# A change to a kernel

A Trainium2 kernel in raw Bass. Each change is traced through the code before it is run; then its result is given, and at the end why.

## The inputs

From the reference program:

~~~python
D_MODEL = 1024
BATCH = 1
SEQ = 512
DEPTH = 2
GRID_W = 64
NA_HEADS = 4
NA_HEAD_DIM = 64
NA_KH = 8
NA_KW = 16
NA_QB = 16
MLA_HEADS = 4
MLA_Q_LORA = 256
MLA_KV_LORA = 128
MLA_NOPE = 64
MLA_ROPE = 32
MLA_V = 64
GQA_HEADS = 8
GQA_KV_HEADS = 2
GQA_HEAD_DIM = 64
N_BRANCHES = 3
FFN_HIDDEN = -(-8 * D_MODEL // (3 * 256)) * 256
Q_BLOCK = 128
ROPE_THETA = 10000.0
AXIAL_THETA = 10000.0
NORM_EPS = 1e-6
N_MOD = 6
DEPTH_2 = 1
CHUNK = 64
EPS = 1e-6
D_A = D_MODEL
CONV_A = 3
D_B = D_MODEL
LRU_HEADS = 16
LRU_BW = D_B // LRU_HEADS
CONV_B = 4
LRU_C = 8.0
D_C = D_MODEL
RWKV_HEAD = 64
RWKV_HEADS = D_C // RWKV_HEAD
R_W = 64
R_A = 64
R_V = 32
R_G = 128
LNX_EPS = RWKV_HEAD * 1e-5
D_FF = 4 * D_MODEL
N_BRANCH = 3
COLS_A = 3 * D_A
COLS_B = 2 * D_B
COLS_GATE = N_BRANCH * D_MODEL
COLS_C = 3 * D_C + R_W + R_A + R_G
N_IN = COLS_A + COLS_B + COLS_GATE + COLS_C
_drawn_inputs = setup_inputs
def setup_inputs(seed=0):
    out = dict(first_inputs(seed))
    for name, value in second_inputs(seed + 1).items():
        if name != "x":
            out[name + "_2"] = value
    return out
def setup_inputs(seed=0):
    import zlib
    import numpy as np
    out = dict(_drawn_inputs(seed))
    spreads = {}
    factors = {'norm_mix_g': 5.019,
     'na_rpb': 4.078,
     'mla_q_norm_g': 8.0,
     'mla_kv_norm_g': 7.279,
     'gqa_q_norm_g': 8.0,
     'gqa_k_norm_g': 8.0,
     'merge_b_2': 8.0,
     'lru_conv_b_2': 8.0,
     'lru_ba_2': 172.362,
     'lru_bi_2': 64.0,
     'rwkv_w2_2': 8.0,
     'rwkv_a0_2': 5.005,
     'rwkv_a2_2': 4.858,
     'rwkv_lnx_g_2': 4.56,
     'rwkv_lnx_b_2': 33.58}
    for name, (base, spread) in spreads.items():
        noise = np.random.default_rng([zlib.crc32(name.encode()), seed]).standard_normal(out[name].shape)
        drawn = base * np.exp(spread * noise) if base else spread * noise
        out[name] = __import__('jax').numpy.asarray(drawn.astype(out[name].dtype))
    for name, factor in factors.items():
        out[name] = (out[name] * factor).astype(out[name].dtype)
    return out
~~~

## The kernel

This version passes the check below. Parts that the changes do not touch are left out, as marked.

~~~python
from contextlib import ExitStack, contextmanager
import numpy as np
import concourse.bass as bass
from concourse import mybir
ALU = mybir.AluOpType
ACT = mybir.ActivationFunctionType
AX_X = mybir.AxisListType.X
F32 = mybir.dt.float32
F32R = mybir.dt.float32r
P = 128
S = 512
D = 1024
KD = D // P
DEPTH = 2
GRID = 64
SKEW = 127 + GRID - 1
FFN = 2816
KF = FFN // P
# ... lines 19 to 25 stand in the diff
T_M, T_SMALL = 12, 4
T_OUT2 = T_B2 + 2 + T_M * KD
T_MLP = T_OUT2 + KD
T_USED = T_MLP + 64
T_TOTAL = -(-T_USED // RING) * RING
FILL_IN = (14, 8, 10, 15, 6, 7, 9, 11, 12, 13)
IN_ORDER = (4, 5, 0, 1, 2, 3) + FILL_IN
NA, GQA, MLA, STEPS_ATT = 0, 8, 24, 32
FIRST = 6
def att_products():
    prods, slots = [], []
    def slot(tile, col=0, cols=1024):
        slots.append((tile, col, cols))
    def add(kind, n, steps, last=True):
        prods.append((kind, n, steps, len(slots) - 1, last))
    def gate(kind, g, m):
        slot(T_MERGE + 4 * m + g)
# ... lines 43 to 50 left out
    for m in range(KD):
        if m < len(small):
            kind, tile, col, cols, steps = small[m]
# ... lines 54 to 69 left out
PRODS, SLOTS = att_products()
PIDX = {(kind, n): p for p, (kind, n, _, _, _) in enumerate(PRODS)}
# ... lines 72 to 74 left out
def fills(s):
    return (4, 3, 3) if s < GQA else (3, 2, 1) if s < MLA - 1 else (2, 1, 1) if s < MLA else (5, 3, 4)
def ends():
    out, at = [], []
# ... lines 79 to 82 left out
    done = 0
# ... lines 84 to 92 left out
COMPACT = {10: (0, 2), 6: (8, 1), 7: (8, 1), 11: (12, 2), 12: (20, 2), 13: (28, 2)}
ROOT_OF = {14: 1, 8: 2, 10: 3, 6: 3, 7: 3, 11: 4, 12: 4, 13: 4}
ROOT_LAST = {14, 8, 7, 13}
R_LAYER = 6
TURNS = ((0, 0, 4), (1, 1, 5), (2, 2, 15), (3, 0, 8), (4, 1, 16))
TURN_AT = {4: (2,), 20: (3, 4)}
PARTS = sum(not last for *_, last in PRODS)
G_OUT = len(SLOTS)
G_GU, G_DOWN = G_OUT + KD, G_OUT + KD + 2 * KF
G_LAYER = G_DOWN + 3 * KD
G_B2 = DEPTH * G_LAYER
G_OUT2 = G_B2 + 2 + T_M * KD
G_MLP = G_OUT2 + KD
G_USED = G_MLP + 64
P_OUT = len(PRODS)
P_GU = P_OUT + KD
P_DOWN = P_GU + 2 * KF
P_LAYER = P_DOWN + KD
P_B2 = DEPTH * P_LAYER
# ... lines 112 to 117 stand in the diff
    l, n = divmod(g, G_LAYER)
    if n >= G_OUT:
        return T_LAYER * l + T_OUT + n - G_OUT, 0, 1024
    tile, col, cols = SLOTS[n]
    return T_LAYER * l + tile, col, cols
C_BANK, C_UNIT = 6, 2
CH = 4
RATE = 0.6065306597126334
LNX_EPS = 64e-5
LEVELS = 6
(W_MUK, W_MUV, W_MUR, W_W0, W_A0, W_KK, W_KA, W_RK, W_LG, W_LB, W_CB, W_CW, W_BA, W_BI, W_AP, W_CA, W_MB
# ... lines 129 to 131 left out
W_X = 34
# ... lines 133 to 136 left out
RW_BANK = {"LT": 2, "L": 4, "GB": 6, "MT": 2, "GK": 4, "X": 2, "T": 4, "TT": 6}
ACC, SC, PT, OB, SUM = 0, 2, 4, 6, 7
SH_M, SC_M, G_M, SH_F, SC_F, G_F = (KD * i for i in range(NMOD))
V_MIX, V_FFN, V_CQ, V_CKV, V_GQ, V_GK, V_LAYER = 0, 8, 16, 18, 19, 20, 21
HALF_SWAP = list(range(16, 32)) + list(range(16))
class Count:
    def __init__(self, const=0, terms=()):
        self.const, self.terms = const, tuple(terms)
    def __add__(self, n):
        return Count(self.const + n, self.terms)
    def __sub__(self, n):
        return self + -n
    def at(self, var, coef):
        return Count(self.const, self.terms + ((var, coef),))
    def half(self):
        assert all(c % 2 == 0 for _, c in self.terms)
        return Count(self.const // 2, ((v, c // 2) for v, c in self.terms))
    def mod(self, n):
        assert all(c % n == 0 for _, c in self.terms)
        return self.const % n
    def value(self):
        out = self.const
        for v, c in self.terms:
            out = v * c + out
        return out
class Steps:
    def __init__(self, eng, sem, per_loop, passed):
        self.passed = passed
        self.eng, self.sem, self.at, self.per_loop = eng, sem, Count(0), per_loop
    def __call__(self, ins):
        ins.then_inc(self.sem, 1)
        self.at = self.at + 1
    def sync(self):
        self.eng.wait_ge(self.sem, self.at.value())
    @contextmanager
    def loop(self, name, n, start=0):
        per = self.per_loop.get(name, 0)
        self.eng.sem_inc(self.passed, 1)
        with self.eng.Fori(start, n) as i:
            before = self.at
            self.at = Count(before.const - start * per, before.terms).at(i, per)
            base = self.at.const
            yield i
# ... lines 180 to 186 stand in the diff
    return mm(out, w_lo, r_hi, start=False, stop=last)
def build(nc, x, c, weights, ada_b, vec1, rpb, vec2_in, vecx_in, tables1, out):
    dram_bias = nc.dram_tensor("bias_rows", (DEPTH * 4 * 15, 127), F32, kind="Internal")
    dram_toeplitz = nc.dram_tensor("bias_toeplitz", (DEPTH * 4, GRID, 15, SKEW), F32, kind="Internal")
    with ExitStack() as ctx:
        def sb(name, shape, dt=F32, into=None):
            return (into or ctx).enter_context(nc.sbuf_tensor(name, shape, dt))
        def sem(name):
            return ctx.enter_context(nc.semaphore(name))
        ps = ctx.enter_context(nc.psum_tensor("ps", [P, 8, S], F32))
        xT = sb("xT", [P, KD, S])
        hR = sb("hR", [P, 2, KD, S], F32R)
        raw = sb("raw", [P, RING, 1024])
        wR = sb("wR", [P, RING, 2, 1024], F32R)
        ident = sb("ident", [P, P])
        ones = sb("ones", [P, P])
        blk = sb("blk", [P, P])
        epsb = sb("epsb", [P, 4])
        sq = sb("sq", [P, 2, S])
        work = sb("work", [P, 4, S])
        vecx = sb("vecx", [P, W_X])
        lm = sb("lm", [P, NMOD * KD])
        gs = sb("gs", [P, 2, KD])
        rt, rs, tmp, hf = (work[:, i, :] for i in range(4))
        region = ExitStack()
        with region:
            mod = sb("mod", [P, DEPTH * NMOD * KD], into=region)
            adab = sb("adab", [P, DEPTH * NMOD * KD], into=region)
            vl = sb("vl", [P, DEPTH * V_LAYER], into=region)
            lvec = sb("lv", [P, V_LAYER], into=region)
# ... lines 217 to 222 stand in the diff
                    pj = sb("pj", [P, 17, S], into=r2)
                    vt = sb("vt", [P, 3, 4, P], into=r2)
# ... lines 225 to 231 stand in the diff
                    rinv = sb("rinv", [P, 4], into=r2)
                    rq = sb("rq", [P, 36], into=r2)
                    with ExitStack() as r3:
                        bias = sb("bias", [P, 4, 14, GRID], into=r3)
                    with ExitStack() as r3:
                        mgacc = sb("mgacc", [P, KD, S], into=r3)
                with ExitStack() as r2:
                    mg = sb("mg", [P, 2, KD, S], F32R, into=r2)
            with ExitStack() as r:
                act_f = sb("act_f", [P, 2, KF, S], F32R, into=r)
# ... lines 242 to 250 stand in the diff
            with ExitStack() as r2:
                vec2 = sb("vec2", [P, KD, W_M], into=r2)
                half2 = sb("half2", [P, KD, W_M], into=r2)
                lev = sb("lev", [P, LEVELS + 4, P], into=r2)
                k1 = sb("k1", [P, KD], into=r2)
                sp = sb("sp", [P, 8, KD], into=r2)
                xaR = sb("xaR", [P, 2, S], F32R, into=r2)
                xgR = sb("xgR", [P, 2, S], F32R, into=r2)
                uR = sb("uR", [P, 2, S], F32R, into=r2)
                shf = sb("shf", [P, 2, S + 4], into=r2)
                kB, vB, rB, aB, gB, kkB, bnB, yB = (sb(n, [P, S], into=r2) for n in
                                                          ("kB", "vB", "rB", "aB", "gB", "kkB", "bnB", "yB"))
                dB, e1, e2 = (sb(n, [P, CH, P + 1], into=r2) for n in ("dB", "e1", "e2"))
                msum = dB[:].rearrange("p a n -> p (a n)")[:, 0:S]
                mid = sb("mid", [P, CH], into=r2)
                sg2 = sb("sg2", [P, 3, S], into=r2)
                mats = {n: sb("rw_" + n, [P, 2, CH, P], into=r2) for n in ("LT", "T", "TT", "X", "MT", "GB", "GK")}
# ... lines 268 to 281 left out
        s_in = sem("s_in")
        s_rows = sem("s_rows")
        s_pad = sem("s_pad")
        s_bias = sem("s_bias")
        raw_ready = [sem(f"raw_ready{i}") for i in range(RING)]
        hi_ready = [sem(f"hi_ready{i}") for i in range(RING)]
        tile_ready = sem("tile_ready")
        tile_used = sem("tile_used")
        ada_used = sem("ada_used")
        cs_tanh = sem("cs_tanh")
        s_c = sem("s_c")
        bank_free = [sem("bank_free0"), sem("bank_free1")]
# ... lines 294 to 301 left out
        scores_ready, max_ready, probs_ready = sem("scores_ready"), sem("max_ready"), sem("probs_ready")
        pv_done, o_used = sem("pv_done"), sem("o_used")
        ot_ready, ot_used = sem("ot_ready"), sem("ot_used")
        mg_ready = sem("mg_ready")
        up_tanh = sem("up_tanh")
        act_ready = sem("act_ready")
        vec_done, act_done = sem("vec_done"), sem("act_done")
        fin_ready = sem("fin_ready")
        acc_ready = sem("acc_ready")
        s_out = sem("s_out")
# ... lines 312 to 359 stand in the diff
            A = nc.scalar.activation
            done = Steps(act, act_done, {}, passed)
            act.wait_ge(s_pad, 1)
            act.dma_start(rows[:, 48:79], rpb).then_inc(s_rows, 16)
# ... lines 364 to 376 stand in the diff
            def root(q, r, width, eps=0):
                act.wait_ge(sq_used, (q + (1 + C_UNIT)).value())
                act.wait_ge(root_used, (r + 1).value())
                A(rt, ps[:, SUM, :], ACT.Sqrt, bias=epsb[:, eps:eps + 1], scale=1.0 / width).then_inc(root_ready, 1)
            def norm(q, r, p):
                for k in range(KD):
                    evacuated(act, p + k)
                    square(xT[:, k, :], q + k)
                root(q + (KD - 1), r, D)
            act.wait_ge(s_pad, 2)
            act.wait_ge(vec_done, 3)
# ... lines 388 to 397 stand in the diff
                        act.wait_ge(tile_used, TI + slot + 1)
                    else:
                        act.wait_ge(part_ready, PARTS * l + sum(not x[4] for x in PRODS[:p + 1]))
                def turn(j):
                    _, tile, _ = TURNS[j]
                    act.wait_ge(vt_turned, 5 * l + j + 1)
                    if 64 * l + 16 * (j // 3) > 0:
                        act.wait_ge(pv_done, 64 * l + 16 * (j // 3))
                    A(vt[:, tile].rearrange("p a n -> p (a n)"), ps[:, PT + j % 2, :], ACT.Copy).then_inc(vt_copied, 1)
                def evacuate(p):
                    kind, n = PRODS[p][:2]
                    bank = ACC + (PR + p) % 2
                    src, freed = ps[:, bank, :], bank_free[(PR + p) % 2]
# ... lines 411 to 413 left out
                    if kind == "in":
                        if n in NORMS:
                            square(src, Count(Q + KD + NORMS[n]))
                        gain = {10: V_GQ, 11: V_GQ, 12: V_GQ, 13: V_GQ, 6: V_CQ, 7: V_CQ + 1}.get(n)
                        scale = 0.125 if n in (0, 1) else 1.0 if gain is None else lvec[:, gain:gain + 1]
                        A(pj[:, n, :], src, ACT.Copy, scale=scale).then_inc(freed, 1)
                    elif kind == "q":
                        A(pj[0:96, n, :], ps[0:96, bank, :], ACT.Copy).then_inc(freed, 1)
                    elif kind == "k":
                        A(pj[0:64, 4 + n, :], ps[0:64, bank, :], ACT.Copy).then_inc(freed, 1)
                    elif kind == "v":
                        A(pj[:, (8, 16)[n], :], src, ACT.Copy).then_inc(freed, 1)
                    else:
# ... lines 427 to 430 left out
                        A(sg[:, j % 2, :], src, ACT.Tanh, scale=0.5).then_inc(freed, 1)
                def roots(t):
# ... lines 433 to 436 left out
                    act.wait_ge(sq_used, q + 1 + C_UNIT)
                    act.wait_ge(root_used, r + 1)
                    if t == 7:
                        A(rt[:, 0:8], ps[:, SUM, 0:8], ACT.Sqrt, bias=epsb[:, 0:1], scale=1.0 / 64)
                        A(rt[:, 8:12], ps[:, SUM, 8:12], ACT.Sqrt, bias=epsb[:, 0:1], scale=1.0 / 256).then_inc(root_ready, 1)
                    else:
                        A(rt[:, 12:36], ps[:, SUM, 12:36], ACT.Sqrt, bias=epsb[:, 0:1], scale=1.0 / 64).then_inc(root_ready, 1)
# ... lines 444 to 447 left out
                for s in range(STEPS_ATT + 1):
                    U = 64 * l + 2 * s
                    if s > 0:
                        for h in range(2):
# ... lines 452 to 454 left out
                            A(pT[:, h].rearrange("p a n -> p (a n)"), ps[:, PT + h, :], ACT.Copy).then_inc(p_copied, 1)
                    if s == STEPS_ATT:
                        break
                    for h in range(2):
# ... lines 459 to 463 left out
                        scale = (1.0 if s < GQA else
                                 rq[:, (0, 12, 20, 28)[(s - GQA) // 4] + 2 * b + h:][:, 0:1] if s < MLA else rq[:, 8 + b:9 + b])
                        n = 2 * (s % 2) + h
                        A(prob[:, h, :], ps[:, SC + h, :], ACT.Exp, bias=nmax[:, h:h + 1], scale=scale,
                          accum_out=rsum[:, n:n + 1]).then_inc(probs_ready, 1)
# ... lines 469 to 479 left out
                with done.loop("gu", KF // 2) as i:
                    for j in range(2):
                        act.wait_ge(act_ready, Count(j - 2 + C_UNIT + 1 + KF * l).at(i, 2).value())
                        act.wait_ge(tile_used, Count(TI + G_GU + 2 * j + 1).at(i, 4).value())
                        A(tg[:, j, :], ps[:, ACC, :], ACT.Tanh, scale=0.5).then_inc(up_tanh, 1)
# ... lines 485 to 490 left out
            for dst, src in ((vec2, vec2_in), (lev, tables1["levels"])):
                act.dma_start(dst[:], src).then_inc(s_in2, 16)
            act.wait_ge(sp_abs, 1)
            A(sp[:, 1, :], sp[:, 0, :], ACT.Exp, scale=-1.0).then_inc(sp_exp, 1)
            act.wait_ge(sp_w, 1)
            A(sp[:, 3, :], sp[:, 2, :], ACT.Ln).then_inc(sp_ln, 1)
            def bank_to(dst, p, t=None, func=ACT.Copy, **kw):
                if t is not None:
                    act.wait_ge(tile_used, (t + 1).value())
                A(dst, ps[:, ACC + p.mod(2), :], func, **kw).then_inc(bank_free[p.mod(2)], 1)
# ... lines 501 to 503 left out
            A(kB[0:64, :], kB[0:64, :], ACT.Tanh).then_inc(xw_tanh, 1)
            act.wait_ge(xw_ready, 2)
            A(vB[:], vB[:], ACT.Tanh, scale=0.5).then_inc(xw_tanh, 1)
            act.wait_ge(xin_ready, 2)
            act.wait_ge(vec2_ready, 1)
            with done.loop("m", KD) as m:
                Pm, Tm = Count(P_B2 + 2).at(m, P_M), Count(G_B2 + 2).at(m, T_M)
                PARTS0 = PARTS * DEPTH
                def part(n):
# ... lines 513 to 530 left out
                A(e1[:], dB[:], ACT.Exp, scale=-1.0).then_inc(e_ready, 1)
                A(e2[:], dB[:], ACT.Exp).then_inc(e_ready, 1)
# ... lines 533 to 536 left out
                A(sg2[:, 2, :], sg2[:, 0, :], ACT.Exp).then_inc(lru_ex, 1)
                A(yB[:], sg2[:, 0, :], ACT.Tanh, scale=-1.0).then_inc(lru_ex, 1)
                bank_to(msum, Pm + 9, Tm + 5)
                act.wait_ge(lq_ready, Count(1).at(m, 1).value())
                A(yB[:], yB[:], ACT.Sqrt).then_inc(lmul_ready, 1)
# ... lines 542 to 546 left out
                for j, dst in enumerate((vtok, btok, ktok)):
                    act.wait_ge(tok_psum, Count(j + 1).at(m, 3).value())
                    A(dst.rearrange("p a n -> p (a n)"), ps[:, 6 + j % 2, :], ACT.Copy).then_inc(tok_ready, 1)
                for c_ in range(CH):
                    for h in range(2):
                        act.wait_ge(u_psum, Count(2 * c_ + h + 1).at(m, 8).value())
                        A(us[:, h, :], ps[:, 2 + h, 0:64], ACT.Copy).then_inc(u_sb, 1)
                    for h in range(2):
                        act.wait_ge(sa_psum, Count(2 * c_ + h + 1).at(m, 8).value())
                        A(sas[:, h, :], ps[:, 4 + h, 0:64], ACT.Copy).then_inc(sa_sb, 1)
                act.wait_ge(y_psum, Count(1).at(m, 1).value())
                A(yB[:], ps[:, 6, :], ACT.Copy).then_inc(y_sb, 1)
# ... lines 559 to 573 left out
        def _(pe):
# ... lines 575 to 584 left out
            def product(t, p, r_hi, r_lo, h_from=None):
                slot, bank = need_tile(t), claim(p)
# ... lines 587 to 608 left out
            def steps_of(t, p, ks, r_hi, r_lo, signal, col=0, width=P, h_from=None):
                slot, bank = need_tile(Count(t)), claim(Count(p))
# ... lines 611 to 623 left out
            for l in range(DEPTH):
                Q, R, PR, TI = 24 * l, R_LAYER * l, P_LAYER * l, G_LAYER * l
# ... lines 626 to 630 left out
                def dense(first, end):
                    for p in range(first, end):
                        kind, n, _, slot, last = PRODS[p]
# ... lines 634 to 638 left out
                        elif kind == "q":
                            pe.wait_ge(lat_ready, 3 * l + 3)
                            slot_, bank = need_tile(Count(t)), claim(Count(PR + p))
                            for k in range(2):
                                col = k * 192 + (n % 2) * 96
# ... lines 644 to 648 left out
                        elif kind == "k":
                            slot_, bank = need_tile(Count(t)), claim(Count(PR + p))
                            col = 64 * (n % 2)
# ... lines 652 to 663 left out
                def turn(j):
                    _, _, tile = TURNS[j]
                    evacuated(pe, Count(PR + {4: 0, 5: 1, 15: PIDX["in", 15], 8: PIDX["v", 0], 16: PIDX["v", 1]}[tile]))
                    before = 64 * l + {0: 0, 1: 0, 2: 8, 3: 40, 4: 40}[j]
# ... lines 668 to 672 left out
                def sum_tile(t):
# ... lines 674 to 676 left out
                    src = sq[:, q.mod(2), :]
# ... lines 678 to 680 left out
                    col, n = COMPACT[t]
                    if t == 6:
                        return
                    for b in range(4):
                        out, cols = ps[:, SUM, col + n * b:col + n * b + n], slice(b * P, (b + 1) * P)
# ... lines 686 to 737 left out
                def fill(n):
# ... lines 739 to 768 left out
                for u in range(KD):
                    slot, bank = need_tile(Count(TI + G_OUT + u)), claim(Count(PR + P_OUT + u))
# ... lines 771 to 775 left out
                    mm.then_inc(tile_used, 1)
                sum_of_sums(Count(Q + 16), Count(R + 5), Count(2 * l + 1))
                pe.sem_inc(passed, 1)
# ... lines 779 to 781 left out
                pe.wait_ge(act_ready, KF + C_UNIT + KF * l)
                for u in range(KD):
                    bank = claim(Count(PR + P_DOWN + u))
                    for t in range(3):
                        slot = need_tile(Count(TI + G_DOWN + 3 * u + t))
                        for k in range(8 * t, min(8 * t + 8, KF)):
                            col = (k - 8 * t) * P
                            mm = three_passes(MM, ps[:, bank, :], weight(slot, 0, col), weight(slot, 1, col),
                                              act_f[:, 0, k, :], act_f[:, 1, k, :], k == 0, k == KF - 1)
                        mm.then_inc(tile_used, 1)
# ... lines 792 to 797 left out
            pe.sem_inc(passed, 1)
            with pe.Fori(0, KD) as m:
# ... lines 800 to 802 left out
                slot = need_tile(Tm + T_SMALL)
                for j, (lo_, hi_, col, src) in enumerate(((0, 64, 0, xaR), (64, P, 0, xaR), (0, P, 1, xgR), (0, P, 2, uR), (0, P, 3, uR))):
# ... lines 805 to 809 left out
                    mm.then_inc(part_ready if j < 4 else tile_used, 1)
# ... lines 811 to 817 left out
                for kind, h, lv in RW:
# ... lines 819 to 829 left out
                    for cc in range(CH):
                        cols = slice(cc * P, (cc + 1) * P)
# ... lines 832 to 848 left out
                for cc in range(CH):
                    n = 2 * cc
                    old, cols = state[:, cc % 2, :], slice(cc * P, (cc + 1) * P)
# ... lines 852 to 873 left out
                MM(ps[:, 3, :], blk[:], bnB[:], start=True, stop=True).then_inc(bn_sum, 1)
                product(Tm + 10, Pm + 14, h_hi, h_lo)
                pe.wait_ge(y_sb, Count(1).at(m, 1).value())
                MM(ps[:, 2, :], blk[:], yB[:], start=True, stop=True).then_inc(mean_ready, 1)
# ... lines 878 to 884 left out
            for hh in range(2):
                pe.sem_inc(passed, 1)
                with pe.Fori(0, 4) as i:
# ... lines 888 to 890 left out
                pe.wait_ge(mlp_ready, 16 + C_UNIT + 16 * hh)
                for u in range(KD):
                        bank = claim(Count(P_MLP + 24 * hh + 16 + u))
                        for t in range(2):
                            slot = need_tile(Count(G_MLP + 32 * hh + 16 + 2 * u + t))
                            for k in range(8):
                                mm = three_passes(MM, ps[:, bank, :], weight(slot, 0, k * P), weight(slot, 1, k * P),
                                                  mlpR[:, 0, 8 * t + k, :], mlpR[:, 1, 8 * t + k, :], t + k == 0, t * 8 + k == 15)
                            mm.then_inc(tile_used, 1)
            sum_of_sums(Count(Q1 + KD), Count(R1 + 1), Count(2 * DEPTH + 2))
        @block.vector
        def _(dve):
            V = nc.vector
            v = Steps(dve, vec_done, STEPS, passed)
            for b in range(2):
# ... lines 906 to 912 stand in the diff
            v(V.memset(ones[:], 1.0))
            for j, e in enumerate((EPS, 0.0, LNX_EPS)):
                ins = V.memset(epsb[:, j:j + 1], e)
                if j < 2:
                    v(ins)
# ... lines 918 to 941 stand in the diff
                dve.wait_ge(root_used, (r + 2).value())
            def split(hi, lo, full, signal, n=1):
                v(V.tensor_copy(hi, full))
                v.sync()
                V.tensor_tensor(lo, full, hi, ALU.subtract).then_inc(signal, n)
            def norm(r, H, scale, shift):
                take_root(r)
                for k in range(KD):
                    full, add = (tmp, hf)[k % 2], lm[:, shift + k:shift + k + 1]
                    if k >= 2:
                        dve.wait_ge(h_ready, (H + (k - 1)).value())
                    v(V.scalar_tensor_tensor(full, xT[:, k, :], gs[:, scale, k:k + 1], rs, ALU.mult, ALU.mult))
# ... lines 954 to 956 left out
                    V.scalar_tensor_tensor(hR[:, 1, k, :], full, add, hR[:, 0, k, :], ALU.add, ALU.subtract).then_inc(h_ready, 1)
            def residual(t, p, m, gate):
                dve.wait_ge(tile_used, (t + 1).value())
                xm = xT[:, m, :]
                V.scalar_tensor_tensor(xm, ps[:, ACC + p.mod(2), :], lm[:, m + gate:m + gate + 1], xm, ALU.mult, ALU.add
                                       ).then_inc(bank_free[p.mod(2)], 1)
            def add_square(q, k):
                dve.wait_ge(sq_ready, (q + (k + 1)).value())
                if k == 1:
                    V.tensor_tensor(tmp, sq[:, q.mod(2), :], sq[:, (q + 1).mod(2), :], ALU.add).then_inc(sq_used, 2)
                elif k > 1:
                    ins = V.tensor_tensor(tmp, sq[:, (q + k).mod(2), :], tmp, ALU.add)
                    ins.then_inc(sq_used, 1)
                if k:
                    dve.wait_ge(sq_used, (q + (k + 1 + C_UNIT)).value())
                if k == KD - 2:
                    dve.sem_inc(acc_ready, 1)
# ... lines 974 to 985 stand in the diff
                v(V.tensor_tensor(bv, bv, colmask[:].unsqueeze(1).broadcast_to([P, 56, GRID]), ALU.add))
                v.sync()
                def ended(p):
                    dve.wait_ge(tile_used, TI + PRODS[p][3] + 1)
                def post(p):
                    kind, m = PRODS[p][:2]
                    gate = GATES.index((GATE_OF[kind], m))
                    evacuated(dve, Count(PR + PIDX[GATE_OF[kind], m]))
                    ended(p)
                    b = (PR + p) % 2
                    if kind == "na":
                        V.scalar_tensor_tensor(mgacc[:, m, :], sg[:, gate % 2, :], 1.0, ps[:, ACC + b, :], ALU.add, ALU.mult
                                               ).then_inc(bank_free[b], 1)
                        return
                    V.scalar_tensor_tensor(tmp, sg[:, gate % 2, :], 1.0, ps[:, ACC + b, :], ALU.add, ALU.mult
                                           ).then_inc(bank_free[b], 1)
                    evacuated(dve, Count(PR + p))
                    if kind == "gqa":
                        v(V.tensor_tensor(mgacc[:, m, :], mgacc[:, m, :], tmp, ALU.add))
# ... lines 1005 to 1010 left out
                    V.scalar_tensor_tensor(mg[:, 1, m, :], tmp, 0.5, mg[:, 0, m, :], ALU.mult, ALU.subtract).then_inc(mg_ready, 1)
                    dve.wait_ge(mg_ready, KD * l + m + 2)
                def rope(t):
                    evacuated(dve, Count(PR + PIDX["in", t]))
                    dve.sem_inc(passed, 1)
# ... lines 1016 to 1020 left out
                    V.tensor_tensor(pj[:, t, :], pj[:, t, :], hf, ALU.add).then_inc(rope_ready, 1)
# ... lines 1022 to 1035 left out
                def q_root(r, at, end, factors):
                    dve.wait_ge(root_ready, R + r + 1)
                    V.reciprocal(rq[:, at:end], rt[:, at:end]).then_inc(root_used, 1)
# ... lines 1039 to 1042 left out
                def kr_rope():
                    evacuated(dve, Count(PR + PIDX["in", 9]))
                    dve.sem_inc(passed, 1)
# ... lines 1046 to 1055 left out
                def q_rope(h):
                    evacuated(dve, Count(PR + PIDX["q", h]))
                    q1 = pj[64:96, h, :]
                    dve.sem_inc(passed, 1)
# ... lines 1060 to 1097 left out
                def maxima(s):
                    b = s % 4
                    for h in range(2):
                        u, src = 64 * l + 2 * s + h, ps[:, SC + h, :]
                        dve.wait_ge(scores_ready, u + 1)
                        if s < GQA:
                            bb = bias[:, 2 * (s // 4) + h, 6 - 2 * b:14 - 2 * b, :].rearrange("p j n -> p (j n)")
                            dve.sem_inc(passed, 1)
# ... lines 1106 to 1108 left out
                        else:
                            scale = (rq[:, (0, 12, 20, 28)[(s - GQA) // 4] + 2 * b + h:][:, 0:1] if s < MLA else rq[:, 8 + b:9 + b])
                            v(V.tensor_reduce(top[:, h:h + 1], src, AX_X, ALU.max, negate=True))
                            v.sync()
                            V.tensor_scalar(nmax[:, h:h + 1], top[:, h:h + 1], scale, None, ALU.mult).then_inc(max_ready, 1)
                def outputs(s):
# ... lines 1115 to 1121 left out
                    tile = s // 4 if s < GQA else 4 + (s - GQA) // 4 if s < MLA else 2 + (s - MLA) // 4
                    if s == GQA + 12:
                        ended(PIDX["v", 1])
                    dve.wait_ge(ot_ready, 32 * l + s + 1)
                    hi, lo = (oT[:, part, tile, (s % 4) * P:(s % 4 + 1) * P] for part in (0, 1))
                    v(V.tensor_copy(hi, ps[:, OB, P:2 * P]))
                    v.sync()
                    V.tensor_tensor(lo, ps[:, OB, P:2 * P], hi, ALU.subtract).then_inc(ot_used, 1)
                for s in range(STEPS_ATT):
                    maxima(s)
                    for p, early in ENDS[s]:
                        if early and PRODS[p][0] in GATE_OF:
                            post(p)
                    between(s)
# ... lines 1136 to 1141 stand in the diff
                outputs(STEPS_ATT - 1)
# ... lines 1143 to 1148 stand in the diff
                        add_square(Count(Q + 16), u - 1)
                for k in range(KD):
# ... lines 1151 to 1168 stand in the diff
                        add_square(Count(Q + 24), u - 1)
                for k in range(KD):
                    evacuated(dve, Count(PR + P_DOWN + k))
            Q0, R0, H0 = 24 * DEPTH + KD, R_LAYER * DEPTH + 1, 2 * KD * DEPTH
            TT, TS, STT = V.tensor_tensor, V.tensor_scalar, V.scalar_tensor_tensor
            dve.sem_inc(m_done, 1)
            dve.sem_inc(shifted, 2)
            dve.sem_inc(mlp_ready, C_UNIT)
            v(V.tensor_copy(gs[:, 0, :], vecx[:, X_N1:X_N1 + KD]))
            v(V.tensor_copy(gs[:, 1, :], vecx[:, X_N2:X_N2 + KD]))
            v(V.memset(lm[:, 0:KD], 0.0))
            v.sync()
            take_root(Count(R0 - 1))
            for k in range(KD):
                STT(xT[:, k, :], xT[:, k, :], vecx[:, X_F1 + k:X_F1 + k + 1], rs, ALU.mult, ALU.mult).then_inc(xf_ready, 1)
# ... lines 1184 to 1193 left out
            V.tensor_scalar(sp[:, 2, :], sp[:, 1, :], 1.0, None, ALU.add).then_inc(sp_w, 1)
# ... lines 1195 to 1212 left out
            def shift(dst, j, mu, signal, count):
                v(TT(tmp, shf[:, j, 2:S + 2], shf[:, j, 3:S + 3], ALU.subtract))
                v.sync()
                STT(dst, tmp, mu, shf[:, j, 3:S + 3], ALU.mult, ALU.add).then_inc(signal, 1)
# ... lines 1217 to 1229 left out
            dve.sem_inc(vec2_ready, 1)
            with v.loop("m", KD) as m:
# ... lines 1232 to 1234 left out
                def col(table, *at):
# ... lines 1236 to 1266 left out
                TT(dB[:], dB[:], mid[:].unsqueeze(2).broadcast_to([P, CH, P + 1]), ALU.subtract).then_inc(d_ready, 1)
                evacuated(dve, Pm + 7)
                evacuated(dve, Pm + 8)
                TS(sg2[:, 0, :], sg2[:, 0, :], 1.0, col(sp, 6), ALU.add, ALU.mult).then_inc(la_ready, 1)
# ... lines 1271 to 1277 left out
                STT(yB[:], yB[:], 2.0, tmp, ALU.mult, ALU.mult).then_inc(lq_ready, 1)
# ... lines 1279 to 1283 left out
                V.tensor_tensor_scan(tmp, sg2[:, 2, :], hf, 0.0, ALU.mult, ALU.add).then_inc(lru_done, 1)
# ... lines 1285 to 1309 left out
                dve.wait_ge(tile_used, (Tm + 9).value())
                STT(shf[:, 0, 3:S + 3], msum, 1.0, ps[:, ACC, :], ALU.mult, ALU.mult).then_inc(bank_free[0], 1)
# ... lines 1312 to 1316 left out
                STT(tmp, shf[:, 0, 3:S + 3], vec(vec2, W_CA + 2), tmp, ALU.mult, ALU.add).then_inc(shifted, 1)
                once(shifted, 5 + 2, 5)
                dve.wait_ge(tile_used, (Tm + 10).value())
                TT(tmp, tmp, ps[:, ACC + 1, :], ALU.mult).then_inc(bank_free[1], 1)
# ... lines 1321 to 1326 left out
                for n, (kind, h, lv) in enumerate(RW):
# ... lines 1328 to 1330 left out
                    src = ps[:, RW_BANK[kind] + h, :].rearrange("p (a n) -> p a n", a=CH)
                    if kind in ("LT", "MT", "GB", "GK"):
                        mask = lev[:, LEVELS + (2 if kind in ("LT", "MT") else 3), :]
                        TT(mats[kind][:, h], src, mask.unsqueeze(1).broadcast_to([P, CH, P]), ALU.mult).then_inc(mat_used, 1)
# ... lines 1335 to 1349 left out
                for cc in range(CH - 1):
                    for h in range(2):
# ... lines 1352 to 1354 left out
                        src = ps[rows_, 7, 0:64]
                        if cc:
                            v(TT(new, src, old, ALU.add))
                            v.sync()
                            src = new
# ... lines 1360 to 1385 left out
                hi, lo = (mR[:, part, bass.ds(m, 1), :].rearrange("p a n -> p (a n)") for part in (0, 1))
# ... lines 1387 to 1404 left out
            for hh in range(2):
                with v.loop("mlp1", 4) as i:
                    for u in range(4):
# ... lines 1408 to 1411 left out
                        hi, lo = (mlpR[:, part, bass.ds(i * 4 + u, 1), :].rearrange("p a n -> p (a n)") for part in (0, 1))
# ... lines 1413 to 1432 left out
def first_weights(a, np):
    out = []
    for l in range(DEPTH):
# ... lines 1436 to 1449 left out
        gu = a["ffn_w_gate_up"][l]
# ... lines 1451 to 1454 left out
def second_weights(a, np):
    w = a["w_in_2"][0]
    rwkv = 8 * D
    col = lambda start: tiles_of(w[:, start:start + D], np)
# ... lines 1459 to 1484 left out
def constants(np):
# ... lines 1486 to 1488 left out
    axial = np.stack([np.concatenate([rc, cc] * 2, 0), np.concatenate([rsn, csn] * 2, 0)], 1)
    mc, ms = rope_table(t, 16, np)
    rope = np.zeros((P, 2, S), np.float32)
# ... lines 1492 to 1501 left out
def kernel(**inputs):
# ... lines 1503 to 1508 left out
    vec1 = np.concatenate([columns(v) for l in range(DEPTH) for v in (
# ... lines 1510 to 1517 left out
    vecx = np.concatenate([columns(v) for v in (a["norm1_g_2"][0], a["norm2_g_2"][0], a["final_g_2"], mu[3 * D:], a["final_norm_g"])], 1)
# ... lines 1519 to 1534 left out
~~~

## The check

Each version is built for the chip and then run in the instruction-level simulator with its race detector on. The run must end, and the outputs must be finite and agree with the reference within bounds. A version can fail by a data race, a semaphore race, a deadlock, NaN or inf, wrong values, a read of memory that it has not written, or a refusal by the build. The simulator fills memory that was never written with NaN and refuses most reads of bytes that still belong to an earlier tile.

## Change 1, to the kernel above

~~~diff
--- before.py
+++ after.py
@@ -19,7 +19,7 @@
 NMOD = 6
 EPS = 1e-6
 RING = 4
-AHEAD = 2
+AHEAD = 1
 T_IN, T_MLA, T_MERGE, T_OUT, T_GU, T_DOWN = 0, 16, 20, 20 + 4 * KD, 20 + 5 * KD, 20 + 5 * KD + 2 * KF
 T_LAYER = T_DOWN + 3 * KD
 T_B2 = DEPTH * T_LAYER
@@ -112,6 +112,35 @@
 P_M = 16
 P_OUT2 = P_B2 + 2 + P_M * KD
 P_MLP = P_OUT2 + KD
+N_ADA = DEPTH * NMOD * KD
+N_FIRST = 2 * KD
+def modulation():
+    due, after, starts, done = {}, [], {}, 0
+    fill = [sum(fills(s)) for s in range(STEPS_ATT)]
+    for p in range(FIRST, len(PRODS)):
+        for s in range(STEPS_ATT):
+            if sum(fill[:s]) >= done:
+                starts[s] = PRODS[p][3]
+        done += PRODS[p][2]
+    places = [(("step", s), 3 if s >= MLA else 1, starts[s]) for s in range(STEPS_ATT)]
+    places += [(("post", m), 1, PRODS[PIDX["mla", m]][3]) for m in range(KD)]
+    left = N_ADA - N_FIRST - sum(n for _, n, _ in places)
+    places += [(("gu", j), left * (j + 1) // KF - left * j // KF, G_GU + 2 * j) for j in range(KF)]
+    for place, n, slot in places:
+        due[place] = n
+        after += [slot + 3] * n
+    assert len(after) == N_ADA - N_FIRST
+    for n in range(1, len(after)):
+        after[n] = max(after[n], after[n - 1])
+        if n > 1 and after[n - 2] == after[n]:
+            after[n] += 1
+    return due, after
+DUE, AFTER = modulation()
+RAW = [("mod", j) for j in range(N_FIRST)]
+for g_ in range(G_USED):
+    RAW.append(("tile", g_))
+    RAW += [("mod", N_FIRST + n) for n, after_ in enumerate(AFTER) if after_ == g_]
+RAW_AT = {what: r for r, what in enumerate(RAW)}
 def ring_source(g):
     if g >= G_B2:
         return T_B2 + g - G_B2, 0, 1024
@@ -180,7 +209,7 @@
             made = self.at.const - base
             assert made == per, (name, made)
         self.at = before + (n - start) * per
-STEPS = {"mod": 1, "gu": 2, "m": 53, "mlp1": 4, "mlp2": 0, "mlp": 16}
+STEPS = {"m": 53, "mlp1": 4, "mlp2": 0, "mlp": 16}
 def three_passes(mm, out, w_hi, w_lo, r_hi, r_lo, first, last):
     mm(out, w_hi, r_hi, start=first, stop=False)
     mm(out, w_hi, r_lo, start=False, stop=False)
@@ -217,6 +246,7 @@
             tab = sb("tab", [P, 2, S], into=region)
             tabm = sb("tabm", [P, 2, S], into=region)
             colmask = sb("colmask", [P, GRID], into=region)
+            cs = sb("cs", [P, D], into=region)
             with ExitStack() as r:
                 oT = sb("oT", [P, 2, 8, S], F32R, into=r)
                 with ExitStack() as r2:
@@ -225,7 +255,7 @@
                     pT = sb("pT", [P, 2, 4, P], into=r2)
                     prob = sb("prob", [P, 2, S], into=r2)
                     osb = sb("osb", [P, 2, P], into=r2)
-                    sg = sb("sg", [P, 2, S], into=r2)
+                    sg = sq
                     nmax = sb("nmax", [P, 2], into=r2)
                     top = sb("top", [P, 2], into=r2)
                     rsum = sb("rsum", [P, 4], into=r2)
@@ -242,9 +272,7 @@
                 tg = sb("tg", [P, 2, S], into=r)
             with ExitStack() as r:
                 rows = sb("rows", [DEPTH * 60, 127], into=r)
-                cs = sb("cs", [P, 2, D], into=r)
-                dots = sb("dots", [P, RING], into=r)
-                prod = sb("prod", [P, D], into=r)
+                ctanh = sb("ctanh", [P, D], into=r)
         passed = sem("passed")
         with ExitStack() as r:
             mR = sb("mR", [P, 2, KD, S], F32R, into=r)
@@ -312,48 +340,44 @@
         def evacuated(eng, p):
             eng.wait_ge(bank_free[p.mod(2)], ((p - p.mod(2)).half() + C_BANK + 1).value())
         block = ctx.enter_context(nc.Block())
-        N_ADA = DEPTH * NMOD * KD
         @block.sync
         def _(sp):
-            sp.dma_start(cs[:, 0, :], c.broadcast_to([P, D])).then_inc(s_c, 16)
-            for u in range(RING):
-                sp.dma_start(raw[:, u, :], weights[u]).then_inc(raw_ready[u], 16)
-            for dst, src in ((adab, ada_b), (vl, vec1), (tab, tables1["axial"]), (vecx, vecx_in), (tabm, tables1["rope"]),
-                             (colmask, tables1["colmask"]), (ident, tables1["ident"]), (blk, tables1["blk"]),
-                             (xT, x)):
-                sp.dma_start(dst[:], src).then_inc(s_in, 16)
-            with sp.Fori(1, N_ADA // RING) as i:
-                for u in range(RING):
-                    sp.wait_ge(ada_used, i * RING + (u - RING + 2))
-                    sp.dma_start(raw[:, u, :], weights[bass.ds(i * RING + u, 1)].rearrange("a p n -> (a p) n")
-                                 ).then_inc(raw_ready[u], 16)
-            for u in range(RING):
-                sp.wait_ge(ada_used, N_ADA - RING + 2 + u)
-                sp.dma_start(raw[:, u, :], weights[N_ADA + ring_source(u)[0]]).then_inc(raw_ready[u], 16)
-            for g in range(RING, G_USED):
-                tile, col, cols = ring_source(g)
-                sp.wait_ge(tile_ready, g - RING + 1)
-                sp.dma_start(raw[:, g % RING, 0:cols], weights[N_ADA + tile, :, col:col + cols]).then_inc(raw_ready[g % RING], 16)
+            sp.dma_start(cs[:], c.broadcast_to([P, D])).then_inc(s_c, 16)
+            for r, (what, n) in enumerate(RAW):
+                if r == RING:
+                    for dst, src in ((xT, x), (adab, ada_b), (vl, vec1), (tab, tables1["axial"]), (vecx, vecx_in),
+                                     (tabm, tables1["rope"]), (colmask, tables1["colmask"]), (ident, tables1["ident"]),
+                                     (blk, tables1["blk"])):
+                        sp.dma_start(dst[:], src).then_inc(s_in, 16)
+                if r >= RING:
+                    before, number = RAW[r - RING]
+                    if before == "mod":
+                        sp.wait_ge(ada_used, number + 1)
+                    else:
+                        sp.wait_ge(tile_ready, number + 1)
+                tile, col, cols = (n, 0, 1024) if what == "mod" else ring_source(n)
+                source = weights[tile if what == "mod" else N_ADA + tile, :, col:col + cols]
+                sp.dma_start(raw[:, r % RING, 0:cols], source).then_inc(raw_ready[r % RING], 16)
             sp.wait_ge(fin_ready, KD)
             sp.dma_start(out, xT[:]).then_inc(s_out, 16)
             sp.wait_ge(s_out, 16)
         @block.gpsimd
         def _(pool):
             def cast(g):
-                u, cols = g % RING, ring_source(g)[2]
-                pool.wait_ge(raw_ready[u], (g // RING + N_ADA // RING + 1) * 16)
+                u, cols, r = g % RING, ring_source(g)[2], RAW_AT["tile", g]
+                pool.wait_ge(raw_ready[r % RING], (r // RING + 1) * 16)
                 if g >= RING:
                     pool.wait_ge(tile_used, g - RING + 1)
                 pool.sem_inc(passed, 1)
-                pool.dma_start(wR[:, u, 0, 0:cols], raw[:, u, 0:cols]).then_inc(hi_ready[u], 16)
+                pool.dma_start(wR[:, u, 0, 0:cols], raw[:, r % RING, 0:cols]).then_inc(hi_ready[u], 16)
             for g in range(AHEAD):
                 cast(g)
             for g in range(G_USED):
                 if g + AHEAD < G_USED:
                     cast(g + AHEAD)
-                u, cols = g % RING, ring_source(g)[2]
+                u, cols, r = g % RING, ring_source(g)[2], RAW_AT["tile", g]
                 pool.wait_ge(hi_ready[u], (g // RING + 1) * 16)
-                nc.gpsimd.tensor_tensor(wR[:, u, 1, 0:cols], raw[:, u, 0:cols], wR[:, u, 0, 0:cols], ALU.subtract
+                nc.gpsimd.tensor_tensor(wR[:, u, 1, 0:cols], raw[:, r % RING, 0:cols], wR[:, u, 0, 0:cols], ALU.subtract
                                         ).then_inc(tile_ready, 1)
         @block.scalar
         def _(act):
@@ -364,13 +388,14 @@
             act.wait_ge(s_rows, 16)
             act.dma_start(dram_bias.ap(), rows[:]).then_inc(s_rows, 16)
             act.wait_ge(s_c, 16)
-            A(cs[:, 1, :], cs[:, 0, :], ACT.Tanh, scale=0.5).then_inc(cs_tanh, 1)
+            A(ctanh[:], cs[:], ACT.Tanh, scale=0.5).then_inc(cs_tanh, 1)
+            act.wait_ge(s_rows, 32)
+            def toeplitz(l):
+                for lh in range(4 * l, 4 * l + 4):
+                    act.dma_start(bass.AP(dram_toeplitz, GRID * 15 * SKEW * lh, [[SKEW, 15], [15 * SKEW + 1, GRID], [1, 127]]),
+                                  bass.AP(dram_bias, 127 * 15 * lh, [[127, 15], [0, GRID], [1, 127]])).then_inc(s_rows, 16)
+            toeplitz(0)
             act.wait_ge(s_in, 16 * 9)
-            act.wait_ge(s_rows, 32)
-            for lh in range(DEPTH * 4):
-                act.dma_start(bass.AP(dram_toeplitz, GRID * 15 * SKEW * lh, [[SKEW, 15], [15 * SKEW + 1, GRID], [1, 127]]),
-                              bass.AP(dram_bias, 127 * 15 * lh, [[127, 15], [0, GRID], [1, 127]])).then_inc(s_rows, 16)
-            act.wait_ge(s_rows, 32 + 16 * DEPTH * 4)
             def square(src, q):
                 act.wait_ge(sq_used, (q + (1 - 2 + C_UNIT)).value())
                 A(sq[:, q.mod(2), :], src, ACT.Square).then_inc(sq_ready, 1)
@@ -388,10 +413,13 @@
             for l in range(DEPTH):
                 Q, R, PR, TI = 24 * l, R_LAYER * l, P_LAYER * l, G_LAYER * l
                 norm(Count(Q), Count(R), Count(PR - KD))
+                act.wait_ge(s_rows, 32 + 64 * (l + 1))
                 for half in range(2):
                     for h in range(4):
                         src = dram_toeplitz.ap()[l * 4 + h, :, 1 - half:15 - half, GRID - 1:127]
                         act.dma_start(bias[64 * half:64 * half + 64, h], src).then_inc(s_bias, 16)
+                if l == 0:
+                    toeplitz(1)
                 def ended(p):
                     slot, last = PRODS[p][3:]
                     if last:
@@ -906,7 +934,6 @@
                 dve.sem_inc(bank_free[b], C_BANK)
             dve.sem_inc(sq_used, C_UNIT)
             dve.sem_inc(root_used, 1)
-            dve.sem_inc(ada_used, 1)
             dve.sem_inc(mg_ready, 1)
             dve.sem_inc(act_ready, C_UNIT)
             V.memset(rows[:], 0.0).then_inc(s_pad, 1)
@@ -918,24 +945,28 @@
                 else:
                     ins.then_inc(s_pad, 1)
             dve.wait_ge(cs_tanh, 1)
-            v(V.tensor_scalar(cs[:, 1, :], cs[:, 1, :], 1.0, 0.5, ALU.add, ALU.mult))
+            v(V.tensor_scalar(ctanh[:], ctanh[:], 1.0, 0.5, ALU.add, ALU.mult))
             v.sync()
-            v(V.tensor_tensor(cs[:, 0, :], cs[:, 0, :], cs[:, 1, :], ALU.mult))
+            v(V.tensor_tensor(cs[:], cs[:], ctanh[:], ALU.mult))
             v.sync()
-            with v.loop("mod", N_ADA // RING) as i:
-                for u in range(RING):
-                    dve.wait_ge(raw_ready[u], i * 16 + 16)
-                    dve.wait_ge(ada_used, i * RING + (u + 1))
+            def modulate(first, n):
+                for j in range(first, first + n):
+                    r = RAW_AT["mod", j]
+                    dve.wait_ge(raw_ready[r % RING], (r // RING + 1) * 16)
                     dve.sem_inc(passed, 1)
-                    V.tensor_tensor_reduce(prod[:], raw[:, u, :], cs[:, 0, :], 1.0, 0.0, ALU.mult, ALU.add,
-                                           accum_out=dots[:, u:u + 1]).then_inc(ada_used, 1)
-                dve.wait_ge(ada_used, i * RING + (RING + 1))
-                dve.sem_inc(passed, 1)
-                v(V.tensor_copy(mod[:, bass.ds(i * RING, RING)], dots[:]))
-                v.sync()
+                    V.tensor_tensor_reduce(raw[:, r % RING, :], raw[:, r % RING, :], cs[:], 1.0, 0.0, ALU.mult, ALU.add,
+                                           accum_out=mod[:, j:j + 1]).then_inc(ada_used, 1)
+                return first + n
+            rows_done = modulate(0, N_FIRST)
             dve.wait_ge(s_in, 16 * 9)
-            v(V.tensor_tensor(mod[:], mod[:], adab[:], ALU.add))
-            v.sync()
+            def take_modulation(l, first, end):
+                a = l * NMOD * KD
+                dve.wait_ge(ada_used, a + end)
+                v(V.tensor_tensor(lm[:, first:end], mod[:, a + first:a + end], adab[:, a + first:a + end], ALU.add))
+                v.sync()
+            def take_gain(n, scale, gain):
+                v(V.scalar_tensor_tensor(gs[:, n, :], lm[:, scale:scale + KD], 1.0, lvec[:, gain:gain + KD], ALU.add, ALU.mult))
+                v.sync()
             def take_root(r):
                 dve.wait_ge(root_ready, (r + 1).value())
                 V.reciprocal(rs, rt).then_inc(root_used, 1)
@@ -974,12 +1005,10 @@
             for l in range(DEPTH):
                 Q, R, PR, TI = 24 * l, R_LAYER * l, P_LAYER * l, G_LAYER * l
                 H = 2 * KD * l
-                v(V.tensor_copy(lm[:], mod[:, l * NMOD * KD:(l + 1) * NMOD * KD]))
                 v(V.tensor_copy(lvec[:], vl[:, l * V_LAYER:(l + 1) * V_LAYER]))
                 v.sync()
-                v(V.scalar_tensor_tensor(gs[:, 0, :], lm[:, SC_M:SC_M + KD], 1.0, lvec[:, V_MIX:V_MIX + KD], ALU.add, ALU.mult))
-                v(V.scalar_tensor_tensor(gs[:, 1, :], lm[:, SC_F:SC_F + KD], 1.0, lvec[:, V_FFN:V_FFN + KD], ALU.add, ALU.mult))
-                v.sync()
+                take_modulation(l, 0, N_FIRST)
+                take_gain(0, SC_M, V_MIX)
                 norm(Count(R), Count(H), 0, SH_M)
                 dve.wait_ge(s_bias, 128 * l + 128)
                 bv = bias[:].rearrange("p h j n -> p (h j) n")
@@ -1136,6 +1165,8 @@
                     if s:
                         outputs(s - 1)
                     behind(s)
+                    if l == 0:
+                        rows_done = modulate(rows_done, DUE["step", s])
                     for p, early in ENDS[s]:
                         if not early and PRODS[p][0] in GATE_OF:
                             post(p)
@@ -1143,6 +1174,10 @@
                 for p in range(MERGED, P_OUT):
                     if PRODS[p][0] in GATE_OF:
                         post(p)
+                        if l == 0:
+                            rows_done = modulate(rows_done, DUE["post", PRODS[p][1]])
+                take_modulation(l, N_FIRST, NMOD * KD)
+                take_gain(1, SC_F, V_FFN)
                 for u in range(KD):
                     residual(Count(TI + G_OUT + u), Count(PR + P_OUT + u), u, G_M)
                     if u:
@@ -1151,18 +1186,18 @@
                     evacuated(dve, Count(PR + P_OUT + k))
                 norm(Count(R + 5), Count(H + KD), 1, SH_F)
                 dve.wait_ge(h_ready, H + 2 * KD)
-                with v.loop("gu", KF // 2) as i:
-                    for j in range(2):
-                        t, p = Count(TI + G_GU + 2 * j).at(i, 4), Count(PR + P_GU + 2 * j).at(i, 4)
-                        dve.wait_ge(up_tanh, Count(j + 1 + KF * l).at(i, 2).value())
-                        V.scalar_tensor_tensor(tmp, tg[:, j, :], 1.0, ps[:, ACC, :], ALU.add, ALU.mult).then_inc(bank_free[0], 1)
-                        evacuated(dve, p)
-                        dve.wait_ge(tile_used, (t + 2).value())
-                        V.scalar_tensor_tensor(hf, ps[:, ACC + 1, :], 0.5, tmp, ALU.mult, ALU.mult).then_inc(bank_free[1], 1)
-                        evacuated(dve, p + 1)
-                        hi, lo = (act_f[:, part, bass.ds(i * 2 + j, 1), :].rearrange("p a n -> p (a n)") for part in (0, 1))
-                        split(hi, lo, hf, act_ready)
-                        dve.wait_ge(act_ready, Count(j + 1 + C_UNIT + KF * l).at(i, 2).value())
+                for j in range(KF):
+                    t, p = Count(TI + G_GU + 2 * j), Count(PR + P_GU + 2 * j)
+                    dve.wait_ge(up_tanh, j + 1 + KF * l)
+                    V.scalar_tensor_tensor(tmp, tg[:, j % 2, :], 1.0, ps[:, ACC, :], ALU.add, ALU.mult).then_inc(bank_free[0], 1)
+                    evacuated(dve, p)
+                    dve.wait_ge(tile_used, (t + 2).value())
+                    V.scalar_tensor_tensor(hf, ps[:, ACC + 1, :], 0.5, tmp, ALU.mult, ALU.mult).then_inc(bank_free[1], 1)
+                    evacuated(dve, p + 1)
+                    split(act_f[:, 0, j, :], act_f[:, 1, j, :], hf, act_ready)
+                    dve.wait_ge(act_ready, j + 1 + C_UNIT + KF * l)
+                    if l == 0:
+                        rows_done = modulate(rows_done, DUE["gu", j])
                 for u in range(KD):
                     residual(Count(TI + G_DOWN + 3 * u + 2), Count(PR + P_DOWN + u), u, G_F)
                     if u:
~~~

### Trace

1. The hunks in order.
   - `AHEAD` goes from 2 to 1.
   - `modulation()` builds `DUE` and `AFTER`; `RAW` and `RAW_AT` merge 96 modulation rows with the weight tiles on one `raw` ring.
   - `STEPS` drops "mod" and "gu".
   - `cs` becomes persistent, `sg = sq`, `ctanh` replaces `cs`/`dots`/`prod` in the rows region.
   - The SP queue walks `RAW`; the Pool `cast` takes its `raw` slot from `RAW_AT`.
   - ACT splits the Toeplitz DMAs by layer on `s_rows`.
   - DVE loses the initial `ada_used` increment and the "mod" loop, and gains `modulate`, `take_modulation` and `take_gain`.
   - Its "gu" loop is unrolled.

2. Counts of rows. `left` is 80 minus the steps and posts. Steps 0..23 give 24 and steps 24..31 give 24; the posts give 8; so 24 remain for 22 gu places, one or two each. The sum is 80, so the assert holds. `take_modulation(0, 16, 48)` waits `ada_used` for 48, and 16 + 48 + 8 = 72 are issued by then. Layer 1 first waits for 64, later for 96. Layer 0's gu loop brings the count to 96. All are met.

3. Is `modulate` called too often in the post loop? It runs for every gated product in `range(MERGED, P_OUT)`, although `DUE["post", m]` is counted once per m. The fills add up to 8·10 + 15·6 + 4 + 8·12 = 270. If the ten fill inputs cost 80, q/k/v 14, gates 24·8 = 192, na 16, gqa 32 and mla 16, the total is 350. The 80 left over are exactly eight mla gates plus eight mla products. So only mla products are posted there, one per m. The line that sets `MERGED` is left out, but this count agrees with `PIDX["mla", m]` in `places`.

4. The ring, first trips. Entries 0..3 are modulation rows 0..3, loaded without a wait. At r = 4 the nine `s_in` loads go out, then `ada_used >= 1`, which row 0's reduce raises. The removed initial increment is matched: the wait is now `number + 1`. Entries 16, 17, … are tiles 0, 1, …; tile 0 waits `raw_ready[0] >= 80`, that is (16//4 + 1)·16, and slot 0 has then had five loads. A slot's next load is issued only after `tile_ready` or `ada_used` for its old entry. Only one load per semaphore is in flight, so the Trainium skill's DMA page warning about two in-flight DMAs sharing one semaphore does not bite.

5. Reuse of a raw slot. `tile_ready` comes from the Pool subtract, issued after `hi_ready`, so both the cast DMA and the subtract have finished reading. For a row, the reduce writes in place over `raw` and its completion raises `ada_used`. Input and output are the same elements, so the pattern does not run ahead of itself.

6. Can Pool lock up? In trip g it issues `cast(g + 1)` before `tile_ready` for g. That cast needs tile g+1 in `raw`, which needs entry r−4 freed. If three rows lay between tiles g and g+1, entry r−4 would be tile g itself, a cycle. The rule `after[n - 2] == after[n]` bumps the third, so at most two rows sit in a gap. With two rows, entry r−3 is tile g and r−4 lies before it. With `AHEAD` = 1 this cycle closes.

7. Can DVE wait for a row behind tiles that need DVE? A row of a place has after ≥ slot + 3. Tiles up to slot + 3 precede it; tile slot + 2 becomes ready once slot + 3 is loaded, and any rows before that belong to earlier places, already reduced in program order. Step s starts with a product at `starts[s]` and fills at most 12 k-steps, so what DVE needs first lies in that range.

8. The crowded case, steps 24..31: three rows land as a, a, a+1 with a = slot + 3. The third row's r−4 is tile slot + 3. Its readiness needs `cast(slot + 4)`, hence tile slot used. That product has at most 8 k-steps left, and the step fills 12. Its bank claim needs product p−2 evacuated; p−2 ended in step s−1 or earlier, so a late post for it was in an earlier trip or comes early. `ends()` is partly left out, so this part rests on the visible structure. No cycle is seen.

9. Posts and gu. `post(m)` precedes its row; the row sits three tiles on, and r−4 is about tile slot+1 at the latest, ready with tile slot−2 used. For gu place j, DVE has finished tiles G_GU + 2j and +1; the row comes after +3. The last, j = 21, falls after G_GU + 45, inside the ring. No circular wait appears.

10. Is `sg = sq` safe? Squares for `NORMS` come from input products; the fill inputs stand ahead of the gates. `roots` waits `sq_used` for the sums' last read before ACT, in its own queue, reaches a later gate Tanh. In the other direction, posts read `sg` on DVE before `residual`, and ACT squares after the bank release that `residual` raises. The gate branch's waits (427 to 430) are left out; the visible ordering does not need more.

11. `ctanh` lies about 508 to 4604 bytes into a region whose other tenant there is `oT` (32768 bytes, first in `r`). `oT` is written by DVE in `outputs`, after DVE's own `v.sync()` on the last `ctanh` read. The `bias` DMA, which ACT issues early, lands beyond `oT` and `pj`, so it misses `ctanh`. `rows` was read before `s_rows` reached 32, which precedes `s_bias`, which DVE awaits.

12. Space: `cs` adds 4096 bytes for all of `region`, while dropping `sg` removes 4096 in the attention branch, so its peak is unchanged. The `act_f` branch reaches 126100 + 94208 = 220308 against 225620 from the printed attention tensors. That is no new peak.

13. `s_rows`: two loads make 32, four Toeplitz DMAs make 96 = 32 + 64, awaited before `toeplitz(1)` is issued; layer 1 awaits 160. No wait can be met by foreign increments.

14. `lm`, `gs`: written after `ada_used` and `s_in`, followed by `v.sync()`. The gs[1] write comes before `norm(..., 1, SH_F)`, and `G_M` before `residual`. The unrolled gu keeps `up_tanh`, `tile_used` and `act_ready` at j + const, the values the ACT loop's counts use. `vec_done >= 3` still means ones and two epsb columns.

15. Forecast: no fault is found. The riskiest new access is the row load sharing `raw` with tiles, which could cycle; it is closed by `after[n] += 1` with `AHEAD = 1`. The remaining doubt is the left-out gate waits and `ends()`. The version is expected to pass.

Verdict before the run: it passes the check (chance of passing: 80 in 100).

### Result

The version passed the check. It also gave the right result on a Trainium2 chip.

## Why change 1 passed

A near version deadlocked:

~~~text
DeadlockException: Deadlock detected!
simulate(): machine quiescent with 7 timeline(s) still parked — deadlock:
  Core 0: PL waits for SP, SP waits for PL.
  The program has branches, so an instruction said to be still to come may never run.
  Core 0: PL is stuck at I-1235 (EventSemaphore, just before kernel.py:368): raw_ready1 (Sem146) is 112 and must be >= 128. SP I-117 (DMACopy, kernel.py:356) would add 16, but SP is stuck at it; 131 more instructions would add to it.
[cut]
~~~

From that version to this one:

~~~diff
--- before.py
+++ after.py
@@ -20,5 +20,5 @@
 EPS = 1e-6
 RING = 4
-AHEAD = 2
+AHEAD = 1
 T_IN, T_MLA, T_MERGE, T_OUT, T_GU, T_DOWN = 0, 16, 20, 20 + 4 * KD, 20 + 5 * KD, 20 + 5 * KD + 2 * KF
 T_LAYER = T_DOWN + 3 * KD
@@ -131,4 +131,8 @@
         after += [slot + 3] * n
     assert len(after) == N_ADA - N_FIRST
+    for n in range(1, len(after)):
+        after[n] = max(after[n], after[n - 1])
+        if n > 1 and after[n - 2] == after[n]:
+            after[n] += 1
     return due, after
 DUE, AFTER = modulation()
~~~

The fragile place is Pool's lookahead on the merged `raw` ring. In trip g Pool issues `cast(g + AHEAD)` before the subtract that raises `tile_ready` for g, while SP reloads a slot only after entry r − RING is released. So tile g+AHEAD must lie less than `RING` = 4 entries after tile g.

The near version broke this with `AHEAD = 2`. Its Pool waits for `raw_ready1` >= 128. By `(r // RING + 1) * 16` that is entry r = 29, and 112 means seven loads had landed. SP's load of that entry waits for entry 25; since SP waits for PL, that is a tile whose `tile_ready` is missing. Pool reaches the cast of entry 29 two trips early, so entry 25 is most likely tile g and 29 tile g+2, with two modulation rows and tile g+1 between them: distance 4, a cycle.

With `AHEAD = 1` only adjacent tiles matter, and one gap may hold two rows. The line `after[n] += 1`, under `after[n - 2] == after[n]`, keeps it to two. Without it, steps from `MLA` on give three rows one `after` value, again a distance of 4; that combination was not run. The rule comes from the code, the cycle from the message.

The trace in hindsight. The forecast was right. Step 6 decided it: `cast(g + 1)` precedes `tile_ready` for g, three rows in a gap would close a cycle, and the bump allows two. Three details are false, and nothing turned on them. Step 14 puts `tile_used` at j + const, but DVE waits for `TI + G_GU` + 2j + 2 and ACT for one less. Step 13 counts two loads, but the second of those DMAs stores `rows` to `dram_bias`. Step 11 names only `oT` as the other tenant, but `act_f` starts there too; DVE's own `split` writes it, later still. The counts hold: 24 + 24 + 8 rows leave 24 for the gu places, the fills total 270, and the space sums are 220308 and 225620 bytes. Step 3's remaining products, step 8's early posts, step 9's "about tile slot+1" and step 10's gate waits rested on left-out lines or a guess; the pass shows that none of them hid a fault that the simulator sees, and the chip run gave the right result.

To carry over. When extra entries are merged into a ring whose consumer prefetches before releasing, check that the prefetched entry is always fewer than the ring's slots after the entry still held, at the most crowded place of the schedule.
